# A change to a kernel

A Trainium2 kernel in Tile for eight cores. Each change is traced through the code before it is run; then its result is given, and at the end why.

## The inputs

From the reference program:

~~~python
D_MODEL = 1024
BATCH = 1
SEQ = 1024
DEPTH = 2
HEAD_DIM = 64
BLOCK = 128
WINDOW = 128
GRID_W = 64
A_HEADS = 6
A_KV_HEADS = 2
B_HEADS = 6
B_KV_HEADS = 2
C_HEADS = 6
C_V_DIM = 2 * HEAD_DIM
X_HEADS = 4
MEM_LEN = 256
REL_HEADS = 6
REL_BUCKETS = 32
REL_MAX_DIST = 128
ROPE_THETA = 10000.0
EPS = 1e-6
NEG_INF = -1e30
N_EVEN = (DEPTH + 1) // 2
N_ODD = DEPTH // 2
EVEN_MIX = (A_HEADS + B_HEADS + X_HEADS) * HEAD_DIM
ODD_MIX = C_HEADS * C_V_DIM + X_HEADS * HEAD_DIM
EVEN_SPLITS = (A_HEADS * HEAD_DIM, A_KV_HEADS * HEAD_DIM, A_KV_HEADS * HEAD_DIM,
               B_HEADS * HEAD_DIM, B_KV_HEADS * HEAD_DIM, B_KV_HEADS * HEAD_DIM,
               X_HEADS * HEAD_DIM, EVEN_MIX)
ODD_SPLITS = (C_HEADS * HEAD_DIM, C_HEADS * HEAD_DIM, C_HEADS * HEAD_DIM, C_HEADS * HEAD_DIM,
              C_HEADS * C_V_DIM, X_HEADS * HEAD_DIM, ODD_MIX)
EVEN_IN = sum(EVEN_SPLITS)
ODD_IN = sum(ODD_SPLITS)
kernel_name = "hybrid_window_axial_diff_encoder"
def setup_float32(seed: int = 0) -> dict:
    key = jax.random.key(0)
    ks = jax.random.split(key, 21)
    f32 = jnp.float32
    nrm = lambda k, shape, s: jax.random.normal(k, shape, f32) * s
    gain = lambda k, shape: 1.0 + 0.02 * jax.random.normal(k, shape, f32)
    dinv = D_MODEL ** -0.5
    return {
        "x": nrm(ks[0], (BATCH, SEQ, D_MODEL), 1.0),
        "mem": nrm(ks[1], (BATCH, MEM_LEN, D_MODEL), 1.0),
        "rel_bias": nrm(ks[2], (REL_BUCKETS, REL_HEADS), 0.5),
        "mem_norm": gain(ks[3], (D_MODEL,)),
        "final_norm": gain(ks[4], (D_MODEL,)),
        "even_norm": gain(ks[5], (N_EVEN, D_MODEL)),
        "even_w_in": nrm(ks[6], (N_EVEN, D_MODEL, EVEN_IN), dinv),
        "even_sink": nrm(ks[7], (N_EVEN, A_HEADS), 1.0),
        "even_q_norm": gain(ks[8], (N_EVEN, HEAD_DIM)),
        "even_k_norm": gain(ks[9], (N_EVEN, HEAD_DIM)),
        "even_w_mem_kv": nrm(ks[10], (N_EVEN, D_MODEL, 2 * X_HEADS * HEAD_DIM), dinv),
        "even_w_out": nrm(ks[11], (N_EVEN, EVEN_MIX, D_MODEL), EVEN_MIX ** -0.5),
        "odd_norm": gain(ks[12], (N_ODD, D_MODEL)),
        "odd_w_in": nrm(ks[13], (N_ODD, D_MODEL, ODD_IN), dinv),
        "odd_lambda_q1": nrm(ks[14], (N_ODD, HEAD_DIM), 0.1),
        "odd_lambda_k1": nrm(ks[15], (N_ODD, HEAD_DIM), 0.1),
        "odd_lambda_q2": nrm(ks[16], (N_ODD, HEAD_DIM), 0.1),
        "odd_lambda_k2": nrm(ks[17], (N_ODD, HEAD_DIM), 0.1),
        "odd_subln": gain(ks[18], (N_ODD, C_V_DIM)),
        "odd_w_mem_kv": nrm(ks[19], (N_ODD, D_MODEL, 2 * X_HEADS * HEAD_DIM), dinv),
        "odd_w_out": nrm(ks[20], (N_ODD, ODD_MIX, D_MODEL), ODD_MIX ** -0.5),
    }
def setup_float32(seed=0):
    import zlib
    import numpy as np
    out = dict(_drawn_inputs(seed))
    spreads = {}
    factors = {'mem_norm': 8.0,
     'final_norm': 23.778,
     'even_norm': 8.0,
     'even_sink': 8.0,
     'even_q_norm': 8.0,
     'even_k_norm': 8.0,
     'odd_norm': 4.071,
     'odd_lambda_q1': 200.0,
     'odd_subln': 200.0}
    for name, (base, spread) in spreads.items():
        noise = np.random.default_rng([zlib.crc32(name.encode()), seed]).standard_normal(out[name].shape)
        drawn = base * np.exp(spread * noise) if base else spread * noise
        out[name] = __import__('jax').numpy.asarray(drawn.astype(out[name].dtype))
    for name, factor in factors.items():
        out[name] = (out[name] * factor).astype(out[name].dtype)
    return out
def setup_inputs():
    return {k: jnp.asarray(v).astype(jnp.bfloat16) for k, v in setup_float32(0).items()}
~~~

## The kernel

This version passes the check below.

~~~python
import math
from contextlib import ExitStack
import ml_dtypes
import numpy as np
import concourse.bass as bass
from concourse import dve_ops, mybir
F32 = mybir.dt.float32
BF16 = mybir.dt.bfloat16
F16 = mybir.dt.float16
ALU = mybir.AluOpType
ACTF = mybir.ActivationFunctionType
AX = mybir.AxisListType
PSUM = bass.MemoryType.PSUM
DRAM = bass.MemoryType.DRAM
NEG = -1e30
EPS = 1e-6
GROUPS = [list(range(8))]
LAM_INIT = 0.8 - 0.6 * math.exp(-0.3)
LINE = 2560
WL = 1664
def input_shard_spec():
    c8 = ("core_a", "core_b", "hbm")
    return {
        "x": (None, c8, None),
        "even_w_mem_kv": (None, None, c8),
        "odd_w_mem_kv": (None, None, c8),
    }
def _bucket(rel):
    n = np.abs(rel)
    nf = np.maximum(n, 1).astype(np.float32)
    large = 8 + (
        np.log(nf / np.float32(8)) / np.float32(math.log(16.0)) * np.float32(8)
    ).astype(np.int32)
    large = np.minimum(large, 15)
    return np.where(rel > 0, 16, 0) + np.where(n < 8, n, large)
def _onehot():
    m = np.zeros((33, LINE), np.float32)
    for x in range(2048):
        m[int(_bucket(np.array(1023 - x))), x] = 1.0
    for x in range(2048, 2560):
        rel = 255 - (x - 2048)
        row = int(_bucket(np.array(rel))) if abs(rel) <= 128 else 32
        m[row, x] = 1.0
    return m.astype(ml_dtypes.bfloat16)
def _rope():
    inv = 1.0 / (10000.0 ** (np.arange(0, 32, 2, dtype=np.float32) / 32))
    t = np.arange(1024)
    ang = np.concatenate(
        [(t // 64).astype(np.float32)[:, None] * inv, (t % 64).astype(np.float32)[:, None] * inv], -1
    )
    c, s = np.cos(ang).reshape(1024, 2, 1, 16), np.sin(ang).reshape(1024, 2, 1, 16)
    c = np.repeat(c, 2, axis=2).reshape(1024, 64)
    s = np.repeat(s, 2, axis=2).reshape(1024, 64)
    return np.concatenate([c, s], -1).astype(np.float32)
def kernel(tc, ins, outs):
    nc = tc.nc
    ET = mybir.EngineType
    with tc.manual_schedule(engines={ET.PE, ET.Activation, ET.DVE, ET.Pool, ET.SP}):
        _body(tc, nc, ins, outs[0])
def _body(tc, nc, ins, out):
    V, S, T, G = nc.vector, nc.scalar, nc.tensor, nc.gpsimd
    P = 128
    oh_d = nc.inline_tensor(_onehot(), "onehot_c")
    rope_d = nc.inline_tensor(_rope(), "rope_c")
    id_d = nc.inline_tensor(np.eye(128, dtype=np.float16), "ident_h")
    idb_d = nc.inline_tensor(np.eye(128).astype(ml_dtypes.bfloat16), "ident_b")
    vt = np.zeros((8, 2), np.float32)
    vt[0, 0] = NEG
    vt[7, 1] = NEG
    vt_d = nc.inline_tensor(vt, "valid_c")
    with ExitStack() as es:
        cp = es.enter_context(tc.tile_pool(name="cp", bufs=1))
        wp = es.enter_context(tc.tile_pool(name="wp", bufs=2))
        ps_s = es.enter_context(tc.tile_pool(name="ps_s", bufs=2, space=PSUM))
        ps_t = es.enter_context(tc.tile_pool(name="ps_t", bufs=2, space=PSUM))
        ps_o = es.enter_context(tc.tile_pool(name="ps_o", bufs=2, space=PSUM))
        dp = es.enter_context(tc.tile_pool(name="dp", bufs=1, space=DRAM))
        def ctile(shape, dt, name, tag=None):
            return cp.tile(shape, dt, name=name, tag=tag or name)
        def s_tile(shape=(128, 1024)):
            return ps_s.tile(list(shape), F32, name="s", tag="s")
        def t_tile(shape, dt):
            return ps_t.tile(list(shape), dt, name="t", tag="t")
        def o_tile(n=512):
            return ps_o.tile([128, n], F32, name="o", tag="o")
        ld = nc.sync.dma_start
        ev = ctile([128, 10, 768], F16, "ev", "eva")
        evm = ctile([128, 8, 384], F16, "evm", "evb")
        xb = ctile([128, 1024], BF16, "xb")
        idb = ctile([128, 128], BF16, "idb")
        idh = ctile([128, 128], F16, "idh")
        gn = ctile([16, 128], BF16, "gn")
        rope = ctile([128, 2, 64], F32, "rope")
        gqk = ctile([128, 2, 64], BF16, "gqk")
        oh = ctile([33, WL], BF16, "oh", "m1")
        tab = ctile([33, 6], BF16, "tab")
        vtt = ctile([128, 2], F32, "vtt")
        sink = ctile([128, 6], BF16, "sink")
        w0kv = ctile([128, 8, 512], BF16, "w0kv", "t8")
        w0q = ctile([128, 8, 1024], BF16, "w0q", "wq")
        w0g = ctile([128, 8, 1024], BF16, "w0g", "wg")
        mb = ctile([128, 2, 1024], BF16, "mb", "m3")
        wm = ctile([128, 8, 128], BF16, "wm")
        w0d = ins["even_w_in"][0, :, :].rearrange("(k p) c -> p k c", p=128)
        w1d = ins["odd_w_in"][0, :, :].rearrange("(k p) c -> p k c", p=128)
        def ldw(dst, o, src, a, b, step):
            for k in range(0, 8, step):
                ld(out=dst[:, k:k + step, o:o + b - a], in_=src[:, k:k + step, a:b])
        def send(cc, sem, dst, src):
            inc = cc.remote_dma_broadcast_einops(dst, src, remote_sem=sem, repeat="R p f -> S p R f")
            cc.wait_inc(sem, inc, acquire=[dst])
        ld(out=xb[:], in_=ins["x"][0, :, :])
        V.memset(tab[:], NEG)
        warm = ctile([128, 512], F16, "warm", "q32")
        V.memset(warm[:], 0.0)
        S.dma_start(out=idb[:], in_=idb_d[:, :])
        S.dma_start(out=gn[0:8, :], in_=ins["even_norm"][0, :].rearrange("(k p) -> k p", p=128))
        S.dma_start(out=tab[0:32, :], in_=ins["rel_bias"][:, :])
        mhalf = ctile([128, 16], F32, "mhalf")
        G.memset(mhalf[:], -0.5)
        G.dma_start(out=gn[8:16, :], in_=ins["mem_norm"][:].rearrange("(k p) -> k p", p=128))
        G.dma_start(out=idh[:], in_=id_d[:, :])
        G.dma_start(out=gqk[:, 0, :], in_=ins["even_q_norm"][0:1, :].to_broadcast([128, 64]))
        G.dma_start(out=gqk[:, 1, :], in_=ins["even_k_norm"][0:1, :].to_broadcast([128, 64]))
        G.memset(ev[:, 0, 0:384], 0.0)
        G.memset(ev[:, 9, 0:384], 0.0)
        ones = ctile([128, 128], F16, "ones")
        G.memset(ones[:], 1.0)
        es0 = es.enter_context(ExitStack())
        cc0 = es0.enter_context(
            tc.collective(replica_groups=GROUPS, shared_outs=[ev[:, 1:9, :], evm[:]], sems=2)
        )
        ld(out=oh[:, 1152:WL], in_=oh_d[:, 2048:LINE])
        ldw(w0kv, 256, w0d, 1024, 1280, 4)
        pid_s = nc.sync.partition_id()
        ld(out=rope[:].rearrange("p a b -> p (a b)"), in_=rope_d[bass.ds(pid_s * 128, 128), :])
        ldw(w0kv, 0, w0d, 384, 640, 4)
        ldw(w0q, 0, w0d, 0, 384, 4)
        wps = o_tile()
        def warm_pe(n, new=False):
            w = o_tile() if new else wps
            for _ in range(n):
                T.matmul(w[:], ones[:] if new else warm[:, 0:128], wo0[:, 0, 0:512] if new else warm[:], start=True, stop=True)
        def pow_mhalf(dst, src, w):
            G.tensor_tensor(dst, src, mhalf[:, 0:w], op=ALU.pow)
        def rsqrt_mean(dst, ss, n, w):
            V.tensor_scalar(dst, ss, 1.0 / n, EPS, op0=ALU.mult, op1=ALU.add)
            pow_mhalf(dst, dst, w)
        def sumsq(src, dst):
            junk = wp.tile([128, 1024], F16, name="junk", tag="e", bufs=4)
            S.activation(junk[:], src, ACTF.Square, accum_out=dst)
        def copy_out(eng, dst, src):
            if eng is S:
                S.activation(dst, src, ACTF.Copy)
            else:
                eng.tensor_copy(dst, src)
        warm_pe(4)
        ssx = ctile([128, 4], F32, "ssx")
        rx = ctile([128, 4], F32, "rx")
        rx8 = ctile([128, 2], F32, "rx8")
        sumsq(xb[:], ssx[:, 0:1])
        gT = ctile([128, 16], F32, "gT")
        tp = t_tile([128, 8, 128], BF16)
        for k in range(8):
            T.transpose(tp[:, k, :], xb[:, k * 128:(k + 1) * 128], idb[:])
        gp = t_tile([128, 16], BF16)
        T.transpose(gp[:], gn[:], idb[0:16, 0:16])
        V.tensor_copy(gT[:], gp[:])
        hi0 = ctile([128, 8, 128], F16, "hi0", "n1")
        lo0 = ctile([128, 8, 128], F16, "lo0", "n2")
        xT = ctile([128, 8, 128], BF16, "xT", "yT")
        V.tensor_copy(xT[:], tp[:])
        V.tensor_scalar(rx[:, 0:1], ssx[:, 0:1], 1.0 / 1024, EPS, op0=ALU.mult, op1=ALU.add)
        pow_mhalf(rx[:, 0:1], rx[:, 0:1], 1)
        for k in range(8):
            if k % 3 == 2:
                G.tensor_scalar(hi0[:, k, :], xT[:, k, :], gT[:, k:k + 1], None, op0=ALU.mult)
            else:
                S.activation(hi0[:, k, :], xT[:, k, :], ACTF.Copy, scale=gT[:, k:k + 1])
        line_sb = ctile([6, WL], BF16, "line_sb", "m2")
        line_d = dp.tile([6, 1152], BF16, name="line_d")
        lineA_d = dp.tile([6, 512], BF16, name="lineA_d")
        def bias_line(a, b, n):
            lp = o_tile()
            T.matmul(lp[0:6, 0:b - a], tab[:], oh[:, a:b], start=True, stop=True)
            copy_out(V if n else S, line_sb[:, a:b], lp[0:6, 0:b - a])
            warm_pe(n)
        bias_line(1152, WL, 3)
        ld(out=lineA_d[:], in_=line_sb[:, 1152:WL])
        ldw(w0q, 384, w0d, 640, 1024, 4)
        ldw(w0q, 768, w0d, 1280, 1536, 4)
        biasA = ctile([128, 6, 384], BF16, "biasA", "m6")
        lA_ap = lineA_d[:]
        ld(out=biasA[:], in_=bass.AP(lA_ap.tensor, lA_ap.offset, [[1, 128], [512, 6], [1, 384]]))
        ld(out=vtt[:], in_=vt_d[bass.ds(pid_s, 1), :].to_broadcast([128, 2]))
        ld(out=sink[:], in_=ins["even_sink"][0:1, :].to_broadcast([128, 6]))
        for k in range(8):
            V.scalar_tensor_tensor(
                lo0[:, k, :], xT[:, k, :], gT[:, k:k + 1], hi0[:, k, :], op0=ALU.mult, op1=ALU.subtract
            )
        V.tensor_scalar(rx8[:, 0:1], rx[:, 0:1], 0.125, None, op0=ALU.mult)
        V.tensor_scalar(rx8[:, 1:2], rx[:, 0:1], 0.5, None, op0=ALU.mult)
        rt = ctile([128, 2, 2, 64], F32, "rt")
        for qk in (1, 0):
            for cs in range(2):
                V.scalar_tensor_tensor(
                    rt[:, qk, cs, :], rope[:, cs, :], 0.125 if qk == 0 else 1.0, gqk[:, qk, :],
                    op0=ALU.mult, op1=ALU.mult,
                )
        pay = ctile([128, 768], F16, "pay")
        paym = ctile([128, 384], F16, "paym")
        def proj_hi(ps, w, a, b, klo):
            for k in range(8):
                T.matmul(ps[:, 0:b - a], hi0[:, k, :], w[:, k, a:b], start=(k == 0), stop=(k == 7 and klo == 0))
        def proj_lo(ps, w, a, klo):
            for k in range(8):
                T.matmul(ps[:, 0:klo], lo0[:, k, :], w[:, k, a:a + klo], start=False, stop=(k == 7))
        def rope_combine(dst, t1, t2):
            d = dst.rearrange("p h (s t q) -> p (h s) t q", s=2, t=2)
            a = t1.rearrange("p h (s t q) -> p (h s) t q", s=2, t=2)
            b = t2.rearrange("p h (s t q) -> p (h s) t q", s=2, t=2)
            V.tensor_tensor(d[:, :, 0, :], a[:, :, 0, :], b[:, :, 1, :], op=ALU.subtract)
            V.tensor_tensor(d[:, :, 1, :], b[:, :, 0, :], a[:, :, 1, :], op=ALU.add)
        kb = s_tile((128, 512))
        ka = s_tile((128, 512))
        k32 = ctile([128, 2, 64], F32, "k32")
        bk32 = ctile([128, 2, 64], F32, "bk32")
        rk32 = ctile([128, 2, 64], F32, "rk32")
        ssk = ctile([128, 2], F32, "ssk")
        rsk = ctile([128, 2], F32, "rsk")
        kt = ctile([128, 2, 2, 64], F32, "kt")
        kst = ctile([128, 4, 2, 64], F16, "kst")
        proj_hi(kb, w0kv, 256, 512, 128)
        proj_lo(kb, w0kv, 256, 128)
        S.activation(bk32[:], kb[:, 0:128], ACTF.Copy, scale=rx[:, 0:1])
        ksq = wp.tile([128, 1024], F32, name="ksq", tag="big", bufs=2)
        for h in range(2):
            S.activation(ksq[:, h * 64:h * 64 + 64], bk32[:, h, :], ACTF.Square, accum_out=ssk[:, h:h + 1])
        S.activation(pay[:, 640:768], kb[:, 128:256], ACTF.Copy, scale=rx[:, 0:1])
        proj_hi(ka, w0kv, 0, 256, 128)
        proj_lo(ka, w0kv, 0, 128)
        for cs in range(2):
            V.tensor_tensor(
                kt[:, cs, :, :], bk32[:], rt[:, 1, cs:cs + 1, :].to_broadcast([128, 2, 64]), op=ALU.mult
            )
        rope_combine(rk32[:], kt[:, 0, :, :], kt[:, 1, :, :])
        rsqrt_mean(rsk[:], ssk[:], 64, 2)
        S.activation(k32[:], ka[:, 0:128], ACTF.Copy, scale=rx[:, 0:1])
        S.activation(pay[:, 256:384], ka[:, 128:256], ACTF.Copy, scale=rx[:, 0:1])
        for h in range(2):
            V.tensor_scalar(kst[:, 2 + h, 0, :], rk32[:, h, :], rsk[:, h:h + 1], None, op0=ALU.mult)
            V.scalar_tensor_tensor(
                kst[:, 2 + h, 1, :], rk32[:, h, :], rsk[:, h:h + 1], kst[:, 2 + h, 0, :],
                op0=ALU.mult, op1=ALU.subtract,
            )
        V.tensor_copy(kst[:, 0:2, 0, :], k32[:])
        V.tensor_tensor(kst[:, 0:2, 1, :], k32[:], kst[:, 0:2, 0, :], op=ALU.subtract)
        def k_T(a, dst):
            tk = t_tile([128, 2, 128], F16)
            for i in range(2):
                T.transpose(tk[:, i, :], kst[:, a + i, :, :].rearrange("p a b -> p (a b)"), idh[:])
            V.tensor_copy(dst, tk[:].rearrange("p a b -> p (a b)"))
        qa = s_tile((128, 512))
        proj_hi(qa, w0q, 0, 384, 384)
        k_T(2, pay[:, 384:640])
        k_T(0, pay[:, 0:256])
        send(cc0, cc0.sems[0], ev[:, 1:9, :], pay[:])
        V.tensor_copy(mb[0:1, 0, 0:8], pay[0:1, 0:8])
        for t in range(2):
            ld(out=mb[:, t, :], in_=ins["mem"][0, t * 128:(t + 1) * 128, :])
        ld(out=oh[:, 0:1152], in_=oh_d[:, bass.ds(pid_s * 128, 1152)])
        ldw(w0g, 0, w0d, 1536, 2560, 1)
        ld(out=wm[:, :, 0:64], in_=ins["even_w_mem_kv"][0, :, :].rearrange("(k p) c -> p k c", p=128))
        ld(out=wm[:, :, 64:128], in_=ins["odd_w_mem_kv"][0, :, :].rearrange("(k p) c -> p k c", p=128))
        wo0 = ctile([128, 8, 1024], BF16, "wo0", "wo")
        wo0d = ins["even_w_out"][0, :, :].rearrange("(k p) c -> p k c", p=128)
        ldw(wo0, 0, wo0d, 0, 1024, 1)
        w1kv = ctile([128, 8, 1536], BF16, "w1kv", "w1kv")
        ldw(w1kv, 0, w1d, 768, 1536, 2)
        ldw(w1kv, 768, w1d, 1536, 2304, 2)
        g1 = ctile([128, 1024], BF16, "g1", "gx")
        ld(out=g1[:], in_=ins["odd_norm"][0:1, :].to_broadcast([128, 1024]))
        lv = ctile([128, 4, 64], BF16, "lv")
        for i, n in enumerate(("odd_lambda_q1", "odd_lambda_k1", "odd_lambda_q2", "odd_lambda_k2")):
            ld(out=lv[:, i, :], in_=ins[n][0:1, :].to_broadcast([128, 64]))
        sub = ctile([128, 128], BF16, "sub")
        ld(out=sub[:], in_=ins["odd_subln"][0:1, :].to_broadcast([128, 128]))
        w1q = ctile([128, 8, 1024], BF16, "w1q", "wq")
        ldw(w1q, 0, w1d, 0, 768, 2)
        ldw(w1q, 768, w1d, 2304, 2560, 4)
        w1g = ctile([128, 8, 1024], BF16, "w1g", "wg")
        ldw(w1g, 0, w1d, 2560, 3584, 1)
        proj_lo(qa, w0q, 0, 384)
        q32 = ctile([128, 6, 64], F32, "q32", "q32")
        bq32 = ctile([128, 6, 64], F32, "bq32")
        S.activation(q32[:], qa[:, 0:384], ACTF.Copy, scale=rx8[:, 0:1])
        qb = s_tile((128, 512))
        proj_hi(qb, w0q, 384, 768, 384)
        proj_lo(qb, w0q, 384, 384)
        S.activation(bq32[:], qb[:, 0:384], ACTF.Copy, scale=rx[:, 0:1])
        qT = ctile([128, 16, 2, 128], F16, "qT", "t8")
        def q_split(src, nh):
            qs = wp.tile([128, 6, 2, 2, 64], F16, name="qs", tag="qs", bufs=2)
            V.tensor_copy(qs[:, 0:nh, 0, 0, :], src)
            V.tensor_tensor(qs[:, 0:nh, 1, 0, :], src, qs[:, 0:nh, 0, 0, :], op=ALU.subtract)
            G.tensor_copy(qs[:, 0:nh, 0, 1, :], qs[:, 0:nh, 0, 0, :])
            G.tensor_copy(qs[:, 0:nh, 1, 1, :], qs[:, 0:nh, 1, 0, :])
            return qs
        def q_T(qs, a, n, h0, eng):
            tq = t_tile([128, n, 2, 128], F16)
            for j in range(n):
                for hl in range(2):
                    T.transpose(tq[:, j, hl, :], qs[:, a + j, hl, :, :].rearrange("p a b -> p (a b)"), idh[:])
            copy_out(eng, qT[:, h0:h0 + n, :, :], tq[:])
        pid_v = nc.vector.partition_id()
        qsA = q_split(q32[:], 6)
        V.tensor_scalar(biasA[:, :, 256:384], biasA[:, :, 256:384], vtt[:, 0:1], None, op0=ALU.add)
        V.tensor_scalar(biasA[:, :, 0:128], biasA[:, :, 0:128], vtt[:, 1:2], None, op0=ALU.add)
        xp = s_tile((128, 512))
        proj_hi(xp, w0q, 768, 1024, 256)
        proj_lo(xp, w0q, 768, 256)
        xq32 = ctile([128, 4, 64], F32, "xq32")
        S.activation(xq32[:], xp[:, 0:256], ACTF.Copy, scale=rx8[:, 0:1])
        ssq = ctile([128, 6], F32, "ssq")
        rsq = ctile([128, 6], F32, "rsq")
        sqj = ctile([128, 6, 64], F32, "sqj")
        V.tensor_tensor(sqj[:], bq32[:], bq32[:], op=ALU.mult)
        V.tensor_reduce(ssq[:], sqj[:], axis=AX.X, op=ALU.add)
        rsqrt_mean(rsq[:], ssq[:], 64, 6)
        t1 = ctile([128, 6, 64], F32, "t1", "sqj")
        t2 = ctile([128, 6, 64], F32, "t2", "t2")
        V.tensor_tensor(t1[:], bq32[:], rt[:, 0, 0:1, :].to_broadcast([128, 6, 64]), op=ALU.mult)
        V.tensor_tensor(t2[:], bq32[:], rt[:, 0, 1:2, :].to_broadcast([128, 6, 64]), op=ALU.mult)
        bqr = ctile([128, 6, 64], F32, "bqr", "q32")
        rope_combine(bqr[:], t1[:], t2[:])
        q_T(qsA, 0, 3, 0, S)
        q_T(qsA, 3, 3, 3, S)
        mT = ctile([128, 8, 256], BF16, "mT", "m4")
        tms = [None, None]
        def mem_T(kk):
            tms[kk] = t_tile([128, 4, 256], BF16)
            for k in range(4):
                for t in range(2):
                    c = (kk * 4 + k) * 128
                    T.transpose(tms[kk][:, k, t * 128:(t + 1) * 128], mb[:, t, c:c + 128], idb[:])
        def mem_copy(kk):
            S.activation(mT[:, kk * 4:kk * 4 + 4, :], tms[kk][:], ACTF.Copy)
        nsink = ctile([128, 6], F32, "nsink")
        V.tensor_scalar(nsink[:], sink[:], -1.0, None, op0=ALU.mult)
        y0 = ctile([128, 1024], F16, "y0", "n3")
        def exp_rows(dst, src, nm, l, scale=1.0):
            S.activation(dst, src, ACTF.Exp, bias=nm, scale=scale, accum_out=l)
        def e_tile():
            return wp.tile([128, 1024], F16, name="e", tag="e", bufs=4)
        def et_tile():
            return wp.tile([128, 8, 128], F16, name="et", tag="et", bufs=3)
        def probs_T(e, nt, eng):
            tt = t_tile([128, 8, 128], F16)
            for t in range(nt):
                T.transpose(tt[:, t, :], e[:, t * 128:(t + 1) * 128], idh[:])
            et = et_tile()
            copy_out(eng, et[:, 0:nt, :], tt[:, 0:nt, :])
            return et
        def run_units(units, lag_t, lag_pv, after=()):
            n = len(units)
            st = [None] * n
            after = dict(after)
            for i in range(n + lag_pv):
                if i < n:
                    st[i] = units[i][0]()
                if 0 <= i - lag_t < n:
                    j = i - lag_t
                    st[j] = units[j][1](st[j])
                if 0 <= i - lag_pv < n:
                    j = i - lag_pv
                    units[j][2](st[j])
                if i in after:
                    after[i]()
        def nothing(st=None):
            return st
        def scale_gate(yt, o, r, sg, yc, nh):
            n = nh * 64
            tmp = wp.tile([128, 6, 64], F32, name="ftmp", tag="ftmp", bufs=1)
            V.tensor_tensor(
                tmp[:, 0:nh, :], o[:, 0:n].rearrange("p (h c) -> p h c", h=nh),
                r.unsqueeze(2).to_broadcast([128, nh, 64]), op=ALU.mult,
            )
            G.tensor_tensor(
                yt[:, yc:yc + n], tmp[:, 0:nh, :].rearrange("p h c -> p (h c)"), sg[:, yc:yc + n], op=ALU.mult
            )
        def gate_unit(hT, wf, rhalf, sg):
            def s():
                gps = s_tile()
                for j in range(2):
                    for k in range(8):
                        T.matmul(
                            gps[:, j * 512:(j + 1) * 512], hT[:, k, :], wf()[:, k, j * 512:j * 512 + 512],
                            start=(k == 0), stop=(k == 7),
                        )
                th = wp.tile([128, 1024], F32, name="th", tag="big", bufs=2)
                S.activation(th[:], gps[:], ACTF.Tanh, scale=rhalf)
                zr = wp.tile([128, 1024], F32, name="zr", tag="big", bufs=2)
                S.activation(zr[:], gps[:], ACTF.Copy, scale=rhalf)
                return th, zr
            def stt(x):
                V.scalar_tensor_tensor(sg[:], x[0][:], 1.0, x[1][:], op0=ALU.add, op1=ALU.mult)
            return s, stt
        def cross_unit(qTf, mkTf, mvf, sg, yt, k=None):
            lx = wp.tile([128, 4], F32, name="xl", tag="xl")
            def s():
                xs = s_tile((128, 4, 256))
                for h in range(4):
                    terms = qTf(h)
                    for i, lh in enumerate(terms):
                        T.matmul(xs[:, h, :], lh, mkTf(h), start=(i == 0), stop=(i == len(terms) - 1))
                mx = wp.tile([128, 4], F32, name="xmx", tag="xmx")
                V.tensor_reduce(mx[:], xs[:], axis=AX.X, op=ALU.max, negate=True)
                return xs, mx
            def ex(x):
                xs, mx = x
                e = e_tile()
                for h in range(4):
                    exp_rows(e[:, h * 256:(h + 1) * 256], xs[:, h, :], mx[:, h:h + 1], lx[:, h:h + 1])
                return e
            def t(e):
                return probs_T(e, 8, S)
            def pv(et):
                o = o_tile()
                for h in range(4):
                    for t in range(2):
                        T.matmul(
                            o[:, h * 64:h * 64 + 64], et[:, h * 2 + t, :], mvf(h, t), start=(t == 0), stop=(t == 1)
                        )
                V.reciprocal(lx[:], lx[:])
                if k is not None:
                    V.tensor_scalar(lx[:], lx[:], k, None, op0=ALU.mult)
                scale_gate(yt, o, lx[:], sg, 768, 4)
            return s, ex, t, pv
        win = ctile([128, 3, 384], F16, "win", "m5")
        sg0 = ctile([128, 1024], F32, "sg0", "m4")
        nmA = ctile([128, 6], F32, "nmA")
        lA = ctile([128, 6], F32, "lA")
        seA = ctile([128, 6], F32, "seA")
        oA = [None]
        def a_unit(hp):
            a = hp * 2
            def s():
                sp = s_tile((128, 2, 512))
                for j in range(2):
                    h = a + j
                    kv = h // 3
                    for hl in range(2):
                        T.matmul(
                            sp[:, j, 0:384], qT[:, h, hl, :], win[:, :, kv * 128:(kv + 1) * 128],
                            start=(hl == 0), stop=(hl == 1),
                        )
                sa = wp.tile([128, 2, 384], F32, name="sa", tag="big", bufs=2)
                for j in range(2):
                    h = a + j
                    V.tensor_tensor_reduce(
                        sa[:, j, :], sp[:, j, 0:384], biasA[:, h, ::-1], -1.0, 3e38, ALU.add, ALU.min, nmA[:, h:h + 1]
                    )
                V.tensor_tensor(nmA[:, a:a + 2], nmA[:, a:a + 2], nsink[:, a:a + 2], op=ALU.min)
                return sa
            def ex(sa):
                e = e_tile()
                for j in range(2):
                    h = a + j
                    exp_rows(e[:, j * 384:(j + 1) * 384], sa[:, j, :], nmA[:, h:h + 1], lA[:, h:h + 1], scale=-1.0)
                return e
            def t(e):
                return probs_T(e, 6, V)
            def pv(et):
                if hp == 0:
                    oA[0] = o_tile()
                o = oA[0]
                for j in range(2):
                    h = a + j
                    kv = h // 3
                    for t in range(3):
                        T.matmul(
                            o[:, h * 64:h * 64 + 64], et[:, j * 3 + t, :], win[:, t, 256 + kv * 64:320 + kv * 64],
                            start=(t == 0), stop=(t == 2),
                        )
            return s, ex, t, pv
        nmB = ctile([128, 6], F32, "nmB")
        lB = ctile([128, 6], F32, "lB")
        oB = [None] * 3
        def b_unit(h):
            kv = h // 3
            def s():
                sp = s_tile()
                for j in range(2):
                    for hl in range(2):
                        T.matmul(
                            sp[:, j * 512:(j + 1) * 512], qT[:, 6 + h, hl, :],
                            ev[:, 1 + 4 * j:5 + 4 * j, 384 + kv * 128:512 + kv * 128],
                            start=(hl == 0), stop=(hl == 1),
                        )
                V.tensor_reduce(nmB[:, h:h + 1], sp[:], axis=AX.X, op=ALU.max, negate=True)
                return sp
            def ex(sp):
                e = e_tile()
                exp_rows(e[:], sp[:], nmB[:, h:h + 1], lB[:, h:h + 1])
                return e
            def t(e):
                return probs_T(e, 8, S if h in (1, 3) else V)
            def pv(et):
                p = h // 2
                if h % 2 == 0:
                    oB[p] = o_tile()
                o = oB[p]
                for t in range(8):
                    T.matmul(
                        o[:, (h % 2) * 64:(h % 2) * 64 + 64], et[:, t, :], ev[:, 1 + t, 640 + kv * 64:704 + kv * 64],
                        start=(t == 0), stop=(t == 7),
                    )
                if h % 2:
                    V.reciprocal(lB[:, h - 1:h + 1], lB[:, h - 1:h + 1])
                    if p < 2:
                        scale_gate(y0, o, lB[:, h - 1:h + 1], sg0, 384 + p * 128, 2)
                    else:
                        for q in range(2):
                            c = 640 + q * 64
                            V.scalar_tensor_tensor(
                                y0[:, c:c + 64], o[:, q * 64:q * 64 + 64], lB[:, 4 + q:5 + q], sg0[:, c:c + 64],
                                op0=ALU.mult, op1=ALU.mult,
                            )
            return s, ex, t, pv
        qT1 = ctile([128, 16, 128], F16, "qT1", "m6")
        mkT0 = ctile([128, 4, 256], F16, "mkT0", "wm")
        mkT1 = ctile([128, 2, 256], F16, "mkT1", "kt")
        mk1n = ctile([128, 2, 4, 64], F16, "mk1n", "kst")
        mv1 = ctile([128, 4, 128], F16, "mv1", "xq32")
        def mem_keys():
            G.tensor_copy(
                mk1n[:].rearrange("p t h c -> p h t c"),
                evm[:, 0:4, 256:384].rearrange("p h (t c) -> p h t c", t=2),
            )
            G.tensor_copy(mv1[:], evm[:, 4:8, 256:384])
            G.memset(qT1[:], 0.0)
            tmk = t_tile([128, 4, 256], F16)
            for h in range(4):
                for t in range(2):
                    T.transpose(tmk[:, h, t * 128:(t + 1) * 128], evm[:, h, t * 128:t * 128 + 128], idh[:])
            V.tensor_copy(mkT0[:], tmk[:])
        def mem_keys1():
            tmk1 = t_tile([128, 2, 256], F16)
            for pr in range(2):
                for t in range(2):
                    T.transpose(
                        tmk1[:, pr, t * 128:(t + 1) * 128],
                        mk1n[:, t, 2 * pr:2 * pr + 2, :].rearrange("p a b -> p (a b)"), idh[:],
                    )
            S.activation(mkT1[:], tmk1[:], ACTF.Copy)
        ys = [y0, None]
        yT0 = ctile([128, 8, 128], F16, "yT0", "yT")
        yTs = [yT0, None]
        def chunk_T(i, a, b, eng):
            dt, ident = (F16, idh) if i == 0 else (BF16, idb)
            ty = t_tile([128, b - a, 128], dt)
            for k in range(a, b):
                T.transpose(ty[:, k - a, :], ys[i][:, k * 128:(k + 1) * 128], ident[:])
            copy_out(eng, yTs[i][:, a:b, :], ty[:])
        pps = [None, None]
        def out_mm(i, wo, ks, js=(0, 1), start=False, stop=False):
            for j in js:
                if start:
                    pps[j] = s_tile((128, 512))
                for k in ks:
                    T.matmul(
                        pps[j][:], yTs[i][:, k, :], wo[:, k, j * 512:(j + 1) * 512],
                        start=(start and k == ks[0]), stop=(stop and k == ks[-1]),
                    )
        xu0 = cross_unit(
            lambda h: [qT[:, 12 + h, 0, :], qT[:, 12 + h, 1, :]],
            lambda h: mkT0[:, h, :],
            lambda h, t: evm[:, 4 + h, t * 128:t * 128 + 64],
            sg0, y0,
        )
        au = [a_unit(h) for h in range(3)]
        V.tensor_copy(win[:], ev[:, bass.ds(pid_v, 3), 0:384])
        ea0 = au[0][0]()
        mem_T(0)
        mem_copy(0)
        ea0 = au[0][1](ea0)
        V.tensor_tensor(bqr[:], bqr[:], rsq[:].unsqueeze(2).to_broadcast([128, 6, 64]), op=ALU.mult)
        qsB = q_split(bqr[:], 6)
        mem_T(1)
        mem_copy(1)
        ea1 = au[1][0]()
        ea1 = au[1][1](ea1)
        for t in range(2):
            sumsq(mb[:, t, :], ssx[:, 1 + t:2 + t])
        ta0 = au[0][2](ea0)
        q_T(qsB, 0, 3, 6, V)
        q_T(qsB, 3, 3, 9, V)
        ea2 = au[2][0]()
        ea2 = au[2][1](ea2)
        V.tensor_tensor(seA[:], nmA[:], nsink[:], op=ALU.subtract)
        S.activation(seA[:], seA[:], ACTF.Exp)
        rsqrt_mean(rx[:, 1:3], ssx[:, 1:3], 1024, 2)
        bias_line(0, 512, 0)
        bias_line(512, 1024, 0)
        ta1 = au[1][2](ea1)
        qsX = q_split(xq32[:], 4)
        hm = ctile([128, 2, 8, 256], F16, "hm", "t12")
        for k in range(8):
            S.activation(hm[:, 0, k, :], mT[:, k, :], ACTF.Copy, scale=gT[:, 8 + k:9 + k])
            V.scalar_tensor_tensor(
                hm[:, 1, k, :], mT[:, k, :], gT[:, 8 + k:9 + k], hm[:, 0, k, :], op0=ALU.mult, op1=ALU.subtract
            )
        V.tensor_tensor(lA[:], lA[:], seA[:], op=ALU.add)
        V.reciprocal(lA[:], lA[:])
        gu = gate_unit(hi0, lambda: w0g, rx8[:, 1:2], sg0)
        gs = gu[0]()
        bias_line(1024, 1152, 0)
        ld(out=line_d[:], in_=line_sb[:, 0:1152])
        biasN = ctile([128, 6, 1024], BF16, "biasN", "t12")
        la = line_d[:]
        for h in range(6):
            ld(
                out=biasN[:, h, :],
                in_=bass.AP(la.tensor, la.offset + h * 1152, [[1, 128], [1, 1024]]),
            )
        au[0][3](ta0)
        au[1][3](ta1)
        bu = [b_unit(h) for h in range(6)]
        st = [None] * 7
        st[0] = bu[0][0]()
        st[0] = bu[0][1](st[0])
        gu[1](gs)
        ta2 = au[2][2](ea2)
        q_T(qsX, 0, 4, 12, V)
        m32 = ctile([128, 2, 128], F32, "m32", "n3")
        mp = o_tile(256)
        for t in range(2):
            for hl in range(2):
                for k in range(8):
                    T.matmul(
                        mp[:, t * 128:(t + 1) * 128], hm[:, hl, k, t * 128:(t + 1) * 128], wm[:, k, :],
                        start=(hl == 0 and k == 0), stop=(hl == 1 and k == 7),
                    )
        for t in range(2):
            S.activation(m32[:, t, :], mp[:, t * 128:(t + 1) * 128], ACTF.Copy, scale=rx[:, 1 + t:2 + t])
        st[1] = bu[1][0]()
        au[2][3](ta2)
        scale_gate(y0, oA[0], lA[:], sg0, 0, 6)
        pm0 = paym[:, 0:256].rearrange("p (t a c) -> p t a c", t=2, a=2)
        V.tensor_copy(pm0[:, :, 0, :], m32[:, :, 0:64])
        V.tensor_tensor(pm0[:, :, 1, :], m32[:, :, 0:64], pm0[:, :, 0, :], op=ALU.subtract)
        V.tensor_copy(paym[:, 256:384].rearrange("p (t c) -> p t c", t=2), m32[:, :, 64:128])
        send(cc0, cc0.sems[1], evm[:], paym[:])
        es0.close()
        lprod = ctile([128, 2, 64], F32, "lprod")
        lsum = ctile([128, 2], F32, "lsum")
        lexp = ctile([128, 2], F32, "lexp")
        lam = ctile([128, 4], F32, "lam")
        lmi = ctile([128, 1], mybir.dt.int32, "lmi")
        diag1 = ctile([128, 128], F16, "diag1")
        gsub = ctile([128, 128], F32, "gsub")
        def lam_a():
            for i in range(2):
                V.tensor_tensor(lprod[:, i, :], lv[:, 2 * i, :], lv[:, 2 * i + 1, :], op=ALU.mult)
            V.tensor_reduce(lsum[:], lprod[:], axis=AX.X, op=ALU.add)
            S.activation(lexp[:], lsum[:], ACTF.Exp)
        def lam_b():
            V.scalar_tensor_tensor(lam[:, 0:1], lexp[:, 0:1], LAM_INIT, lexp[:, 1:2], op0=ALU.add, op1=ALU.subtract)
            V.scalar_tensor_tensor(lam[:, 1:2], lam[:, 0:1], -1.0, lam[:, 0:1], op0=ALU.mult, op1=ALU.max)
            V.tensor_scalar(lam[:, 1:2], lam[:, 1:2], 1.0, None, op0=ALU.max)
            V.tensor_scalar(
                lmi[:], lam[:, 1:2].bitcast(mybir.dt.int32), 0x7F800000, None, op0=ALU.bitwise_and
            )
            V.reciprocal(lam[:, 1:2], lmi[:].bitcast(F32))
            V.scalar_tensor_tensor(lam[:, 2:3], lam[:, 0:1], -1.0, lam[:, 1:2], op0=ALU.mult, op1=ALU.mult)
            V.scalar_tensor_tensor(lam[:, 3:4], lam[:, 1:2], EPS, lam[:, 1:2], op0=ALU.mult, op1=ALU.mult)
            V.tensor_scalar(diag1[:], idh[:], lam[:, 1:2], None, op0=ALU.mult)
            V.tensor_scalar(gsub[:], sub[:], 1.0 - LAM_INIT, None, op0=ALU.mult)
        un = [bu[0], bu[1], bu[2], bu[3], bu[4], xu0, bu[5]]
        def sm(i):
            st[i] = un[i][0]()
        def ex(i):
            st[i] = un[i][1](st[i])
        def tr(i):
            st[i] = un[i][2](st[i])
        def pv(i):
            un[i][3](st[i])
        ex(1)
        sm(2)
        tr(0)
        ex(2)
        sm(3)
        tr(1)
        pv(0)
        ex(3)
        sm(4)
        tr(2)
        chunk_T(0, 0, 3, V)
        pv(1)
        ex(4)
        mem_keys()
        sm(5)
        tr(3)
        pv(2)
        ex(5)
        sm(6)
        tr(4)
        pv(3)
        chunk_T(0, 3, 4, S)
        ex(6)
        tr(5)
        pv(4)
        pv(5)
        chunk_T(0, 4, 5, S)
        tr(6)
        out_mm(0, wo0, [0, 1, 2, 3, 4], start=True)
        pv(6)
        chunk_T(0, 6, 8, S)
        out_mm(0, wo0, [6, 7])
        chunk_T(0, 5, 6, V)
        out_mm(0, wo0, [5], stop=True)
        mem_keys1()
        warm_pe(6, True)
        pay1k = ctile([128, 768], F16, "pay1k", "pay")
        pay1v = ctile([128, 768], F16, "pay1v", "m2")
        ev1k = ctile([128, 8, 768], F16, "ev1k", "eva")
        ev1v = ctile([128, 8, 768], F16, "ev1v", "evb")
        es1 = es.enter_context(ExitStack())
        cc1 = es1.enter_context(tc.collective(replica_groups=GROUPS, shared_outs=[ev1k[:], ev1v[:]], sems=2))
        x1 = ctile([128, 1024], F32, "x1", "m3")
        h1 = ctile([128, 1024], F16, "h1", "n2")
        hT1 = ctile([128, 8, 128], F16, "hT1", "n1")
        ss1 = ctile([128, 4], F32, "ss1")
        r1 = ctile([128, 4], F32, "r1")
        rd = ctile([128, 2, 128], F16, "rd")
        rbc = ctile([128, 128], F32, "rbc")
        def half(t, j):
            return t[:, j * 512:(j + 1) * 512]
        def add_sq(xout, xin, i, j):
            V.tensor_tensor(half(xout, j), pps[j][:], half(xin, j), op=ALU.add)
            junk = wp.tile([128, 1024], F16, name="junk", tag="e", bufs=4)
            S.activation(junk[:, 0:512], half(xout, j), ACTF.Square, accum_out=ss1[:, 2 * i + j:2 * i + j + 1])
        def x_rsqrt(i):
            V.tensor_tensor(ss1[:, 2 * i:2 * i + 1], ss1[:, 2 * i:2 * i + 1], ss1[:, 2 * i + 1:2 * i + 2], op=ALU.add)
            rsqrt_mean(r1[:, 2 * i:2 * i + 1], ss1[:, 2 * i:2 * i + 1], 1024, 1)
        add_sq(x1, xb, 0, 0)
        G.tensor_tensor(half(h1, 0), half(x1, 0), half(g1, 0), op=ALU.mult)
        add_sq(x1, xb, 0, 1)
        V.tensor_tensor(half(h1, 1), half(x1, 1), half(g1, 1), op=ALU.mult)
        for j in range(2):
            th1 = t_tile([128, 4, 128], F16)
            for k in range(4):
                T.transpose(th1[:, k, :], h1[:, (4 * j + k) * 128:(4 * j + k + 1) * 128], idh[:])
            copy_out(S if j else V, hT1[:, 4 * j:4 * j + 4, :], th1[:])
        x_rsqrt(0)
        V.tensor_scalar(r1[:, 1:2], r1[:, 0:1], 0.5, None, op0=ALU.mult)
        V.tensor_scalar(rd[:, 0, :], idh[:], r1[:, 0:1], None, op0=ALU.mult)
        V.scalar_tensor_tensor(rd[:, 1, :], idh[:], r1[:, 0:1], rd[:, 0, :], op0=ALU.mult, op1=ALU.subtract)
        def proj1_T(ps, w, o, blocks):
            for i in blocks:
                for k in range(8):
                    T.matmul(
                        ps[:, i * 128:(i + 1) * 128], w[:, k, o + i * 128:o + (i + 1) * 128], hT1[:, k, :],
                        start=(k == 0), stop=(k == 7),
                    )
        kp = [s_tile((128, 512)) for _ in range(2)]
        proj1_T(kp[0], w1kv, 0, range(3))
        rps = t_tile([128, 128], F32)
        for i in range(2):
            T.matmul(rps[:], ones[:], rd[:, i, :], start=(i == 0), stop=(i == 1))
        S.activation(rbc[:], rps[:], ACTF.Copy)
        lam_a()
        proj1_T(kp[1], w1kv, 384, range(3))
        for j in range(2):
            V.tensor_tensor(
                pay1k[:, j * 384:(j + 1) * 384].rearrange("p (a b) -> p a b", a=3),
                kp[j][:, 0:384].rearrange("p (a b) -> p a b", a=3),
                rbc[:].unsqueeze(1).to_broadcast([128, 3, 128]), op=ALU.mult,
            )
        send(cc1, cc1.sems[0], ev1k[:], pay1k[:])
        lam_b()
        for j in range(2):
            vp = s_tile((128, 512))
            for k in range(8):
                T.matmul(
                    vp[:, 0:384], hT1[:, k, :], w1kv[:, k, 768 + j * 384:768 + (j + 1) * 384],
                    start=(k == 0), stop=(k == 7),
                )
            S.activation(pay1v[:, j * 384:(j + 1) * 384], vp[:, 0:384], ACTF.Copy, scale=r1[:, 0:1])
        send(cc1, cc1.sems[1], ev1v[:], pay1v[:])
        es1.close()
        evo = ctile([128, 8, 1024], BF16, "evo", "w1kv")
        es2 = es.enter_context(ExitStack())
        cc2 = es2.enter_context(tc.collective(replica_groups=GROUPS, shared_outs=[evo[:]], sems=1))
        gf = ctile([128, 1024], BF16, "gf", "gx")
        ld(out=gf[:], in_=ins["final_norm"][:].unsqueeze(0).to_broadcast([128, 1024]))
        wo1 = ctile([128, 8, 1024], BF16, "wo1", "wo")
        S.activation(wo1[0:1, 0, 0:8], pay1v[0:1, 384:392], ACTF.Copy)
        wo1d = ins["odd_w_out"][0, :, :].rearrange("(k p) c -> p k c", p=128)
        ldw(wo1, 0, wo1d, 0, 1024, 1)
        qd = qT1[:].rearrange("p (a b) q -> p a b q", b=2)
        for j in range(2):
            qp = s_tile((128, 512))
            proj1_T(qp, w1q, j * 512, range(4))
            for b in range(2):
                p0 = b * 64
                V.scalar_tensor_tensor(
                    qd[p0:p0 + 64, 4 * j:4 * j + 4, b, :],
                    qp[p0:p0 + 64, :].rearrange("p (a q) -> p a q", a=4), 0.125,
                    rbc[p0:p0 + 64, :].unsqueeze(1).to_broadcast([64, 4, 128]), op0=ALU.mult, op1=ALU.mult,
                )
        sg1 = ctile([128, 1024], F32, "sg1", "m5")
        y1 = ctile([128, 1024], BF16, "y1", "n3")
        yT1 = ctile([128, 8, 128], BF16, "yT1", "yT")
        ys[1], yTs[1] = y1, yT1
        th1 = ctile([128, 1024], F32, "th1", "m4")
        def gate_half(j):
            gps = o_tile()
            for k in range(8):
                T.matmul(gps[:], hT1[:, k, :], w1g[:, k, j * 512:(j + 1) * 512], start=(k == 0), stop=(k == 7))
            S.activation(half(th1, j), gps[:], ACTF.Tanh, scale=r1[:, 1:2])
            return gps
        def gate_stt(j, gps):
            V.scalar_tensor_tensor(half(sg1, j), half(th1, j), 1.0, gps[:], op0=ALU.add, op1=ALU.mult)
            a, n = (0, 4) if j == 0 else (512, 2)
            s3 = sg1[:, a:a + n * 128].rearrange("p (h e) -> p h e", h=n)
            G.tensor_tensor(s3, s3, gsub[:].unsqueeze(1).to_broadcast([128, n, 128]), op=ALU.mult)
        xu1 = cross_unit(
            lambda h: [qT1[:, 12 + h, :]],
            lambda h: mkT1[:, h // 2, :],
            lambda h, t: mv1[:, h, t * 64:t * 64 + 64],
            sg1, y1, r1[:, 1:2],
        )
        nmC = ctile([128, 12], F32, "nmC")
        lC = ctile([128, 12], F32, "lC")
        cC = ctile([128, 6], F32, "cC")
        elC = ctile([128, 6], F32, "elC")
        ssC = ctile([128, 6], F32, "ssC")
        rvC = ctile([128, 6], F32, "rvC")
        oC = [None] * 6
        def c_unit(h):
            def s(i):
                j12 = i * 6 + h
                sp = s_tile()
                for j in range(2):
                    T.matmul(
                        sp[:, j * 512:(j + 1) * 512], qT1[:, j12, :],
                        ev1k[:, 4 * j:4 * j + 4, (j12 // 2) * 128:(j12 // 2 + 1) * 128],
                        start=True, stop=True,
                    )
                sb = wp.tile([128, 1024], F32, name="sb", tag="big", bufs=2)
                V.tensor_tensor_reduce(
                    sb[:], sp[:], biasN[:, h, ::-1], -1.0, 3e38, ALU.add, ALU.min, nmC[:, j12:j12 + 1]
                )
                return e_tile(), sb, j12
            def ex(x):
                e, sb, j12 = x
                exp_rows(e[:], sb[:], nmC[:, j12:j12 + 1], lC[:, j12:j12 + 1], scale=-1.0)
            def diag(es_):
                l1, l2 = lC[:, h:h + 1], lC[:, 6 + h:7 + h]
                E = V if h == 5 else G
                V.reciprocal(cC[:, h:h + 1], l2)
                E.tensor_tensor(cC[:, h:h + 1], cC[:, h:h + 1], l1, op=ALU.mult)
                d2 = wp.tile([128, 128], F16, name="d2", tag="d2")
                E.tensor_scalar(d2[:], idh[:], cC[:, h:h + 1], lam[:, 2:3], op0=ALU.mult, op1=ALU.mult)
                G.tensor_tensor(elC[:, h:h + 1], l1, l1, op=ALU.mult)
                G.tensor_scalar(elC[:, h:h + 1], elC[:, h:h + 1], lam[:, 3:4], None, op0=ALU.mult)
                return d2
            def t_half(es_, d2, et, half):
                tt = t_tile([128, 4, 128], F32)
                for t in range(4):
                    c = (half * 4 + t) * 128
                    T.matmul(tt[:, t, :], es_[0][0][:, c:c + 128], diag1[:], start=True, stop=False)
                    T.matmul(tt[:, t, :], es_[1][0][:, c:c + 128], d2[:], start=False, stop=True)
                copy_out(S if half == 0 else V, et[:, half * 4:half * 4 + 4, :], tt[:])
            def pv(et):
                oC[h] = o_tile(128)
                o = oC[h][:]
                for t in range(8):
                    T.matmul(
                        o, et[:, t, :], ev1v[:, t, h * 128:(h + 1) * 128], start=(t == 0), stop=(t == 7)
                    )
                sqj1 = wp.tile([128, 128], F32, name="sqj1", tag="sqj1")
                S.activation(sqj1[:], o, ACTF.Square, accum_out=ssC[:, h:h + 1])
            def fin():
                rv = rvC[:, h:h + 1]
                G.tensor_scalar(rv, ssC[:, h:h + 1], 1.0 / 128, elC[:, h:h + 1], op0=ALU.mult, op1=ALU.add)
                pow_mhalf(rv, rv, 1)
                G.tensor_tensor(rv, rv, r1[:, 1:2], op=ALU.mult)
            def fin_y():
                c = h * 128
                V.scalar_tensor_tensor(
                    y1[:, c:c + 128], oC[h][:], rvC[:, h:h + 1], sg1[:, c:c + 128],
                    op0=ALU.mult, op1=ALU.mult,
                )
            return s, ex, diag, t_half, pv, fin, fin_y
        cu = [c_unit(h) for h in range(6)]
        es_ = [None] * 6
        d2s = [None] * 6
        ets = [None] * 6
        def c_step(h):
            a, b, c = h < 6, 0 <= h - 2 < 6, 0 <= h - 3 < 6
            if a:
                es_[h] = [cu[h][0](0)]
            if a:
                cu[h][1](es_[h][0])
            if 0 <= h - 1 < 6:
                d2s[h - 1] = cu[h - 1][2](es_[h - 1])
            if a:
                es_[h].append(cu[h][0](1))
            if b:
                ets[h - 2] = et_tile()
                cu[h - 2][3](es_[h - 2], d2s[h - 2], ets[h - 2], 0)
            if a:
                cu[h][1](es_[h][1])
            if b:
                cu[h - 2][3](es_[h - 2], d2s[h - 2], ets[h - 2], 1)
            if 0 <= h - 4 < 5:
                cu[h - 4][6]()
            if c:
                cu[h - 3][4](ets[h - 3])
                cu[h - 3][5]()
        c_step(0)
        g0 = gate_half(0)
        xe = xu1[1](xu1[0]())
        c_step(1)
        gate_stt(0, g0)
        xt = xu1[2](xe)
        g1_ = gate_half(1)
        c_step(2)
        gate_stt(1, g1_)
        xu1[3](xt)
        c_step(3)
        c_step(4)
        c_step(5)
        c_step(6)
        chunk_T(1, 6, 8, V)
        c_step(7)
        out_mm(1, wo1, [6, 7], start=True)
        c_step(8)
        chunk_T(1, 0, 4, S)
        out_mm(1, wo1, [0, 1, 2, 3])
        chunk_T(1, 4, 5, S)
        out_mm(1, wo1, [4])
        cu[5][6]()
        chunk_T(1, 5, 6, V)
        out_mm(1, wo1, [5], stop=True)
        x2 = ctile([128, 1024], F32, "x2", "m4")
        fo = ctile([128, 1024], BF16, "fo", "n1")
        xg = ctile([128, 1024], F32, "xg", "m3")
        add_sq(x2, x1, 1, 0)
        G.tensor_tensor(half(xg, 0), half(x2, 0), half(gf, 0), op=ALU.mult)
        add_sq(x2, x1, 1, 1)
        x_rsqrt(1)
        V.tensor_tensor(half(xg, 1), half(x2, 1), half(gf, 1), op=ALU.mult)
        S.activation(half(fo, 0), half(xg, 0), ACTF.Copy, scale=r1[:, 2:3])
        V.tensor_scalar(half(fo, 1), half(xg, 1), r1[:, 2:3], None, op0=ALU.mult)
        send(cc2, cc2.sems[0], evo[:], fo[:])
        es2.close()
        nc.sync.dma_start(out=out[0, :, :].rearrange("(r p) f -> p r f", p=128), in_=evo[:])
~~~

## The check

Each version is built for the chip and then run in the instruction-level simulator with its race detector on. The run must end, and the outputs must be finite and agree with the reference within bounds. A version can fail by a data race, a semaphore race, a deadlock, NaN or inf, wrong values, a read of memory that it has not written, or a refusal by the build. The simulator fills memory that was never written with NaN and refuses most reads of bytes that still belong to an earlier tile. Tile gives a tile its slot at its first write; tiles of one tag take their slots in the order in which the code first writes them, while other ready work may be reordered; a deadlock over slots is found when the kernel is built.

## Change 1, to the kernel above

~~~diff
--- before.py
+++ after.py
@@ -3,7 +3,8 @@
 import ml_dtypes
 import numpy as np
 import concourse.bass as bass
-from concourse import dve_ops, mybir
+from concourse import mybir
+from concourse.libnrt import PhysicalAddress, get_dma_mask_from_physical, logical_to_physical_core_id
 F32 = mybir.dt.float32
 BF16 = mybir.dt.bfloat16
 F16 = mybir.dt.float16
@@ -955,6 +956,17 @@
         V.tensor_tensor(half(xg, 1), half(x2, 1), half(gf, 1), op=ALU.mult)
         S.activation(half(fo, 0), half(xg, 0), ACTF.Copy, scale=r1[:, 2:3])
         V.tensor_scalar(half(fo, 1), half(xg, 1), r1[:, 2:3], None, op0=ALU.mult)
-        send(cc2, cc2.sems[0], evo[:], fo[:])
+        for arm in tc.SwitchCoreId([mybir.EngineType.Pool, mybir.EngineType.SP], n=128):
+            rank = arm.logical % 8
+            chip = [
+                PhysicalAddress.from_phys(logical_to_physical_core_id(arm.logical - rank + q, 0)) for q in range(8)
+            ]
+            masks = [get_dma_mask_from_physical(p.phys, chip[0].phys) for p in chip]
+            cc2.remote_dma(
+                evo[:, rank, :], fo[:], remote_sem=cc2.sems[0],
+                pid=chip[0].pnc, routing_id=chip[0].rid, dma_engine_mask=masks[rank],
+            )
+            if rank == 0:
+                cc2.wait_inc(cc2.sems[0], sum(m.bit_count() for m in masks), acquire=[evo[:]])
+                nc.sync.dma_start(out=out[0, :, :].rearrange("(r p) f -> p r f", p=128), in_=evo[:])
         es2.close()
-        nc.sync.dma_start(out=out[0, :, :].rearrange("(r p) f -> p r f", p=128), in_=evo[:])
~~~

### Trace

1. The diff, in order.
   - Imports: `dve_ops` is dropped from the `concourse` import, and `PhysicalAddress`, `get_dma_mask_from_physical` and `logical_to_physical_core_id` are added.
   - Tail: `send(cc2, cc2.sems[0], evo[:], fo[:])` is removed. A `SwitchCoreId` over Pool and SP with 128 arms replaces it. Each arm issues one `cc2.remote_dma` of `fo` into `evo[:, rank, :]` with semaphore `cc2.sems[0]`.
   - In the arms with `rank == 0`, the wait on `cc2.sems[0]` and the store of `evo` to `out` follow.
   - The unconditional store after `es2.close()` is removed. No pool tag, PSUM bank or tile shape changes.

2. Is the dropped name used? A search of the body for `dve_ops` finds only the import line. The compute instructions used are called through `V`, `S`, `T` and `G`. No NameError follows. Whether importing that module has a side effect is not printed.

3. Arm arithmetic. For logical 0, rank is 0 and `chip` lists logical cores 0 to 7. For logical 5, rank is 5 and the list starts at 5 - 5 + 0 = 0, again cores 0 to 7. For logical 127, 127 % 8 = 7 and the list is 120 to 127. So `chip[0]` is always the core of rank 0 in the same group of eight, and `masks[rank]` is the mask for the path from this core to that one. The indices stay within 8.

4. Shapes. `evo` is `[128, 8, 1024]` BF16, so `evo[:, rank, :]` is `[128, 1024]`, 2048 bytes per partition. `fo` is `[128, 1024]` BF16. The dtypes are equal, so there is no cast, and both sides are SBUF. Dim 0 steps partitions on each side and the later dim is contiguous. Ranks 0 to 7 fill the slots `evo[:, 0]` to `evo[:, 7]`, disjoint and complete.

5. Does the slot order match the token order? The removed `send` used `"R p f -> S p R f"`, where R is the sending rank, and the store uses `"(r p) f -> p r f"`. `x` comes already sharded by `input_shard_spec`, and the table rows are picked by `partition_id()`. The new index is `arm.logical % 8`. The two agree if `partition_id` counts logical cores within the group; with `GROUPS = [list(range(8))]` the printed lines give no different numbering.

6. Semaphore count. Each sender's DMA runs on the engines of its mask, and each participating engine posts +1, as the Trainium skill's DMA page explains for completion counts. Rank 0 waits for `sum(m.bit_count() for m in masks)`. If the masks held 2 bits each, eight senders would post 16 and the wait would be 16. For unequal masks the sum is still exact, because rank 0 and rank q compute `masks[q]` from the same pair of addresses. Could an early arrival from one sender stand in for a late one? The wait takes the full total and no sender contributes twice, so it passes only after all eight. How `remote_dma` counts for a given mask is not printed; the code's own formula is consistent with it.

7. Is `fo` complete before it is sent? `fo` halves are written by `S.activation(half(fo, 0), ...)` and `V.tensor_scalar(half(fo, 1), ...)`. The DMA reads `fo[:]` as a tracked operand, so both writers precede it through generated waits. The read is inside a control-flow block, which the scheduler treats as a unit, so the dependencies attach to that unit. Nothing writes `fo` afterwards.

8. Can a remote write land in `evo` of rank 0 while `w1kv` is still read there? `evo` has tag `w1kv`, and the last readers of `w1kv` are the V projections before `send(cc1, cc1.sems[1], ...)`. `evo` is declared in `shared_outs=[evo[:]]` when `cc2` is entered, the same place as before. The ready signals of that collective are what hold back peers, and the new transfer is still issued through `cc2`. The target region is within the declared output. The bytes are therefore released under the same handshake as the broadcast had.

9. The store in rank 0. `cc2.wait_inc(..., acquire=[evo[:]])` stands directly before `nc.sync.dma_start(out=..., in_=evo[:])` in the same arm, so all eight slots are acquired before SP reads them. SP is one of the two switch engines, and Pool is the other, so the instructions in the arm have their queues present. No read of an unfilled slot results.

10. Ranks 1 to 7. They neither receive from a sender on `cc2.sems[0]` nor declare a wait on it, so no declared wait lacks its increments: the only wait, at rank 0, gets all eight contributions, its own included. No cycle forms, since the senders wait only for readiness. `es2.close()` then runs on all cores, as before. Whether the close insists on a wait by every core is not printed.

11. What of `out` on ranks 1 to 7? There the only store to `out` is gone, so their copies are never written. If the check read each core's copy, NaN would turn up. `input_shard_spec` names only inputs and no output is sharded, so the complete tensor at rank 0 is one replicated result. The check compares "the outputs" with the reference without saying from which core. This is the open point; the complete result exists at rank 0.

12. Neighbours. The DMA in each arm moves 256 KiB once to one receiver, where before every core received eight slots. No transpose DMA is in flight beside it: all transposes here are TensorE ones, so the skill's warning on crossbar transposes beside remote writes does not apply.

13. Weighing. No unordered access, short count or cycle was found. The riskiest new access is the remote write of eight cores into `evo` on rank 0 followed by SP's read, closed by the `wait_inc` on the sum of the mask bits with `acquire=[evo[:]]`. The remaining doubts are the unwritten `out` on the other seven cores, which would show as NaN, and the builder's acceptance of the asymmetric collective. The forecast is a pass with moderate confidence.

Verdict before the run: it passes the check (chance of passing: 64 in 100).

### Result

The version passed the check.

## Why change 1 passed

A near version read memory that it had not written, or went out of bounds:

~~~text
concourse.bass_interp.WorkerFailure: Worker process crashed during simulation: 2 (exit code 1), 3 (exit code 1), 6 (exit code 1)
Worker 2 raised RuntimeError: Attempt to read data for sbuf tensor evo_1141 (id: 139) accessed memory that's potentially conflicting with
- w1kv_334 (line 80, id: 48)
(The other workers' errors are in this exception's `raised`, and on stderr.)
~~~

From that version to this one:

~~~diff
--- before.py
+++ after.py
@@ -957,5 +957,5 @@
         S.activation(half(fo, 0), half(xg, 0), ACTF.Copy, scale=r1[:, 2:3])
         V.tensor_scalar(half(fo, 1), half(xg, 1), r1[:, 2:3], None, op0=ALU.mult)
-        for arm in tc.SwitchCoreId([mybir.EngineType.Pool], n=128):
+        for arm in tc.SwitchCoreId([mybir.EngineType.Pool, mybir.EngineType.SP], n=128):
             rank = arm.logical % 8
             chip = [
@@ -969,4 +969,4 @@
             if rank == 0:
                 cc2.wait_inc(cc2.sems[0], sum(m.bit_count() for m in masks), acquire=[evo[:]])
+                nc.sync.dma_start(out=out[0, :, :].rearrange("(r p) f -> p r f", p=128), in_=evo[:])
         es2.close()
-        nc.sync.dma_start(out=out[0, :, :].rearrange("(r p) f -> p r f", p=128), in_=evo[:])
~~~

The weak point is the store's read of `evo`. Only the core with `rank == 0` receives the eight slots, and only it declares the count: `cc2.wait_inc(cc2.sems[0], sum(m.bit_count() for m in masks), acquire=[evo[:]])`. By a settled fact about the tools, `wait_inc` executes nothing itself; it makes that core's later reads of `evo` wait for the count. What keeps the version right is that `nc.sync.dma_start(out=out[0, :, :].rearrange("(r p) f -> p r f", p=128), in_=evo[:])` now stands under the same `if rank == 0:`, directly after it, with SP added to the switch so that the arm can hold an SP instruction.

In the near version the same store stood after `es2.close()`, so all eight cores read `evo`. Workers 2, 3 and 6 crashed; worker 2 was refused because `evo` "accessed memory that's potentially conflicting with" `w1kv`. Both have tag `w1kv`, and on that core no sender had written `evo`, since every arm targets `chip[0]`. Waiting cannot help there: after the join a read waits for the largest count that any arm announced, but the join itself pads the arms that announced less, and the data go to another core. The rule comes from the check and the message: the simulator refuses most reads of bytes that still belong to an earlier tile, this store's read of `evo` among them.

The sum of mask bits covers each of the eight senders once, so the read at rank 0 follows all slots.

The trace in hindsight. Steps 9 and 10 decided it: the read sits behind the acquire on the one receiving core, and the other seven neither declare a count nor read `evo`. Step 10's "the only wait, at rank 0" is loose, since `wait_inc` only declares a count; the conclusion stands because the store carries the wait. Step 12 is true in both halves but sets a sender's count beside a receiver's: per sender the change is from eight receivers to one, and rank 0 still receives eight slots, 2 MiB. The result settles the doubts of steps 10 and 11: the close accepts cores that declare no count, and an unwritten `out` on ranks 1 to 7 did not fail the check. Steps 5, 6 and 8 rested on unprinted builder behaviour: rank numbering, mask counts, ready signals.

To carry over. When a broadcast to all cores becomes a send to one core, check that every later read of the destination, the final store included, runs only on the core that receives and declares the count.
